# A change to a kernel

A Trainium2 kernel in raw Bass. Each change is traced through the code before it is run; then its result is given, and at the end why.

## The inputs

From the reference program:

~~~python
D_MODEL = 1024
BATCH = 1
SEQ = 512
DEPTH = 1
DEC_BATCH = 1
DEC_SEQ = 64
PAST_LEN = 512
CHUNK = 64
N_META = 16
EPS = 1e-6
ATT_HEADS = 8
ATT_KV_HEADS = 4
ATT_HEAD_DIM = 64
ATT_GROUP = ATT_HEADS // ATT_KV_HEADS
ATT_WIDTH = ATT_HEADS * ATT_HEAD_DIM
ATT_KV_WIDTH = ATT_KV_HEADS * ATT_HEAD_DIM
Q_BLOCK = 128
FORGET_BIAS_INIT = 3.0
HG_HEADS = 4
HG_KEY_DIM = 128
HG_VAL_DIM = 128
HG_KEY_WIDTH = HG_HEADS * HG_KEY_DIM
HG_VAL_WIDTH = HG_HEADS * HG_VAL_DIM
MIX_WIDTH = ATT_WIDTH + HG_VAL_WIDTH
IN_SPLITS = (ATT_WIDTH, ATT_KV_WIDTH, ATT_KV_WIDTH, ATT_HEADS,
             HG_KEY_WIDTH, HG_KEY_WIDTH, HG_VAL_WIDTH, HG_VAL_WIDTH)
IN_OFFSETS = tuple(int(o) for o in np.cumsum((0,) + IN_SPLITS))
IN_WIDTH = IN_OFFSETS[-1]
PEER_HEADS = 8
PEER_N_KEYS = 128
PEER_N_EXPERTS = PEER_N_KEYS * PEER_N_KEYS
PEER_TOPK = 16
PEER_HALF = 128
PEER_QUERY_DIM = 2 * PEER_HALF
PEER_TOKEN_BLOCK = 256
kernel_name = "fox_hgrn2_peer_streaming_step"
def setup_inputs(seed: int = 0) -> dict:
    key = jax.random.key(seed)
    ks = jax.random.split(key, 19)
    f32 = jnp.float32
    def nrm(k, shape, scale):
        return jax.random.normal(k, shape, f32) * scale
    return {
        "x_prompt": nrm(ks[0], (BATCH, SEQ, D_MODEL), 1.0),
        "x_sample": nrm(ks[1], (DEC_BATCH, DEC_SEQ, D_MODEL), 1.0),
        "cache_k": nrm(ks[2], (DEPTH, DEC_BATCH, PAST_LEN, ATT_KV_HEADS, ATT_HEAD_DIM), 1.0),
        "cache_v": nrm(ks[3], (DEPTH, DEC_BATCH, PAST_LEN, ATT_KV_HEADS, ATT_HEAD_DIM), 1.0),
        "cache_logf": jax.nn.log_sigmoid(FORGET_BIAS_INIT + nrm(ks[4], (DEPTH, DEC_BATCH, PAST_LEN, ATT_HEADS), 1.0)),
        "state_hgrn": nrm(ks[5], (DEPTH, DEC_BATCH, HG_HEADS, HG_KEY_DIM, HG_VAL_DIM), 0.5),
        "meta_tokens": nrm(ks[6], (N_META, D_MODEL), 1.0),
        "w_in": nrm(ks[7], (DEPTH, D_MODEL, IN_WIDTH), D_MODEL ** -0.5),
        "b_forget": FORGET_BIAS_INIT + nrm(ks[8], (DEPTH, ATT_HEADS), 0.1),
        "hg_lb_logits": nrm(ks[9], (DEPTH + 1, HG_KEY_WIDTH), 0.5),
        "hg_norm_gain": 1.0 + nrm(ks[10], (DEPTH, HG_VAL_WIDTH), 0.02),
        "w_out": nrm(ks[11], (DEPTH, MIX_WIDTH, D_MODEL), MIX_WIDTH ** -0.5),
        "norm1_gain": 1.0 + nrm(ks[12], (DEPTH, D_MODEL), 0.02),
        "norm2_gain": 1.0 + nrm(ks[13], (DEPTH, D_MODEL), 0.02),
        "peer_w_query": nrm(ks[14], (DEPTH, D_MODEL, PEER_HEADS * PEER_QUERY_DIM), D_MODEL ** -0.5),
        "peer_sub_keys": nrm(ks[15], (DEPTH, PEER_HEADS, 2, PEER_N_KEYS, PEER_HALF), PEER_HALF ** -0.5),
        "peer_expert_u": nrm(ks[16], (DEPTH, PEER_N_EXPERTS, D_MODEL), D_MODEL ** -0.5),
        "peer_expert_v": nrm(ks[17], (DEPTH, PEER_N_EXPERTS, D_MODEL), PEER_HEADS ** -0.5),
        "final_norm_gain": 1.0 + nrm(ks[18], (D_MODEL,), 0.02),
    }
def setup_inputs(seed=0):
    import zlib
    import numpy as np
    out = dict(_drawn_inputs(seed))
    spreads = {}
    factors = {'cache_logf': 10.075, 'hg_norm_gain': 3.152, 'final_norm_gain': 8.407, 'norm2_gain': 3.485}
    for name, (base, spread) in spreads.items():
        noise = np.random.default_rng([zlib.crc32(name.encode()), seed]).standard_normal(out[name].shape)
        drawn = base * np.exp(spread * noise) if base else spread * noise
        out[name] = __import__('jax').numpy.asarray(drawn.astype(out[name].dtype))
    for name, factor in factors.items():
        out[name] = (out[name] * factor).astype(out[name].dtype)
    return out
~~~

## The kernel

This version passes the check below. Parts that the changes do not touch are left out, as marked.

~~~python
from contextlib import ExitStack
import concourse.bass as bass
from concourse import mybir
F32 = mybir.dt.float32
I32 = mybir.dt.int32
U32 = mybir.dt.uint32
ALU = mybir.AluOpType
ACT = mybir.ActivationFunctionType
AX_X = mybir.AxisListType.X
P = 128
D = 1024
DC = D // P
EPS = 1e-6
N_META = 16
N_SAMPLE = 64
SEQ = 512
PAST = 512
TILES = 1 + SEQ // P
HEADS = 8
KV_HEADS = 4
KV_W = 256
HD = 64
HG = 4
HK = 128
HW = HG * HK
IN_W = 3080
FG0 = 1024
GROUP_COLS = [0, 512, 1032, 1544, 2056, 2568]
G_Q, G_KV, G_HQ, G_HF, G_HI, G_HGATE = range(6)
FIRST_ORDER = [G_HQ, G_HF, G_HI, G_HGATE, G_Q, G_KV]
LATER_ORDER = [G_HQ, G_HF, G_HGATE, G_KV, G_Q, G_HI]
SQ, SK, SV, SLF, SHQ, SHK, SHL, SHI, SHG = 0, 512, 768, 1024, 1032, 1544, 2056, 2568, 3080
ST_W = 3592
PH = 8
NKEY = 128
TOPK = 16
SLOTS = PH * TOPK
GROUP = 16
S_GROUPS = SLOTS // 2 // GROUP
T_GROUPS = SLOTS // GROUP
GROUPS = S_GROUPS + (TILES - 1) * T_GROUPS
RING = 17
RING_D = 8
STRIP, QUAD = 32, 4
TABLES = 3
PARTS = TILES - 2
WO_RING = 5
LEVELS = [64, 32, 16, 8, 4, 2, 1]
NL = len(LEVELS)
NEG = -1e30
DOT_PLACES = [("start", 8)] + [(f"head{h}", 7) for h in range(HEADS)] + [
    ("levels", 5), ("masks", 5), ("gram1", 4), ("gram2", 4), ("out", 14), ("rows", 32)]
LEFT_PLACES = [("start", 2)] + [(f"head{h}", 2) for h in range(HEADS)] + [
    ("levels", 1), ("masks", 1), ("gram1", 1), ("gram2", 1)]
NEXT_PLACES = [("top", 10)]
LATER = TILES - 1
ITEM_PLACES = [(f"sum{b}", 1) for b in range(3, 6)] + [("start", 1)] + [
    (f"head{h}", 1) for h in range(HEADS)] + [(f"meta{h}", 1) for h in range(HEADS)] + [
    ("levels", 2), ("masks", 1), ("gram1", 1), ("gram2", 1), ("norm", 0), ("out", 0)]
LATER_STORES = 10
ITEMS = 1 + len(GROUP_COLS) * LATER
SCALE = HD ** -0.5
META0 = 64
META1 = META0 + N_META
PROMPT_KEYS = N_META + SEQ
SAMPLE_KEYS = PAST + N_SAMPLE
C_ID, C_FOLD, C_TRI, C_TRIS, C_MASK, C_IOTA = 0, 128, 256, 384, 512, 640
C_LEV = C_IOTA + TOPK
def build(nc, x_prompt, x_sample, cache_kt, cache_v, cache_logf, state_hgrn, meta_tokens, w_in,
# ... lines 70 to 73 left out
    with ExitStack() as ctx:
        def sb(name, shape, dt=F32):
            return ctx.enter_context(nc.sbuf_tensor(name, shape, dt))
        def sem(name):
            return ctx.enter_context(nc.semaphore(name))
        PA, PB, PC, PD = [ctx.enter_context(nc.psum_tensor(n, [P, D], F32)) for n in ("PA", "PB", "PC", "PD")]
        staged = nc.dram_tensor("staged", (LATER, P, ST_W), F32, kind="Internal").ap()
        y_dram = nc.dram_tensor("y_dram", (PARTS, P, D), F32, kind="Internal").ap()
        sums_dram = nc.dram_tensor("sums_dram", (HEADS, SAMPLE_KEYS + PROMPT_KEYS), F32, kind="Internal").ap()
        x1_dram = nc.dram_tensor("x1_dram", (TILES, P, D), F32, kind="Internal").ap()
        arena = sb("arena", [P, (RING + DC) * D])
        x_all = arena[:, 0:LATER * D].rearrange("p (t n) -> p t n", n=D)
        xt_all = arena[:, LATER * D:2 * LATER * D].rearrange("p (t n) -> p t n", n=D)
        buf_e, buf_f, _, _, buf_a, buf_b, buf_c, buf_d = (
            arena[:, i * LATER * 512:(i + 1) * LATER * 512].rearrange("p (t n) -> p t n", n=512) for i in range(8))
        w_ring = [arena[:, first:first + DC * 512].rearrange("p (c n) -> p c n", n=512)
                  for first in (2 * DC * D, 2 * DC * D + DC * 512, 2 * LATER * D, 2 * LATER * D + DC * 512)]
        w_query_sb = arena[:, DC * D:2 * DC * D].rearrange("p (c n) -> p c n", c=DC)
        ring = [arena[:, n * D:(n + 1) * D] for n in [*range(2 * DC, DC + RING), *range(DC)]]
        consts = sb("consts", [P, C_LEV])
        level_masks = sb("level_masks", [P, (NL + 1) * P], mybir.dt.bfloat16)
        ident = consts[:, C_ID:C_ID + P]
# ... lines 96 to 100 left out
        dots_all = sb("dots_all", [P, GROUPS * GROUP])
# ... lines 102 to 155 left out
        staged_act, staged_dve, stored, dve_step, act_step = (sem(n) for n in (
            "staged_act", "staged_dve", "stored", "dve_step", "act_step"))
# ... lines 158 to 175 left out
        b_in, u_free, gelu_done, wgt_done = (sem(n) for n in (
            "b_in", "u_free", "gelu_done", "wgt_done"))
# ... lines 178 to 182 left out
        w_late_in = [sem("w_late_in0"), sem("w_late_in1")]
        w_fg_in, x_later_in, later_ready, later_turned, later_evac = (sem(n) for n in (
            "w_fg_in", "x_later_in", "later_ready", "later_turned", "later_evac"))
        hq_stored = sem("hq_stored")
        item_done, item_evac, item_sigmoid, pool_step, later_done = (sem(n) for n in (
            "item_done", "item_evac", "item_sigmoid", "pool_step", "later_done"))
        later_abs, later_ln, later_hf, later_hf_ln, first_stored, v_in_later = (sem(n) for n in (
            "later_abs", "later_ln", "later_hf", "later_hf_ln", "first_stored", "v_in_later"))
        row_in = [sem(f"row_in{i}") for i in range(RING)]
        wo_in = [sem(f"wo_in{i}") for i in range(WO_RING)]
        def problems(t):
            if t:
                return [(0, P, k_prompt, N_META + P * t, [(0, N_META)] + [(N_META + P * b, P) for b in range(t)])]
            past = [(P * b, P) for b in range(PAST // P)]
            return [(0, N_SAMPLE, k_sample, SAMPLE_KEYS, past + [(PAST, N_SAMPLE)]),
                    (META0, N_META, k_prompt, N_META, [(0, N_META)])]
        def value_rows(t, q0, block, n, g):
            cols = slice(HD * g, HD * (g + 1))
            if t or q0 == META0:
                return v_pr[0:n, block, cols]
            if block < PAST // P:
                return rows_t[:, KV_W * block + HD * g:KV_W * block + HD * (g + 1)]
            return act[0:n, SV + HD * g:SV + HD * (g + 1)]
        def sums_in_of(t):
            return 4 + (1 + t if t else 0)
        def heads_before(t):
            return HEADS * sum(len(problems(i)) for i in range(t))
        def first_level(t):
            return 0 if t else 1
        def ends(t):
            return [(0, 0, P, PB[:, HW:2 * HW])] if t else [(1, 0, N_SAMPLE, PC), (0, META0, N_META, PB)]
        def ends_before(t):
            return sum(len(ends(i)) for i in range(t))
        item_plan, sigmoid_plan, n_items, last_items = {}, {}, 0, []
        for place, n in ITEM_PLACES:
            item_plan[place] = list(range(n_items, n_items + n))
            sigmoid_plan[place] = last_items
            n_items, last_items = n_items + n, item_plan[place]
        assert n_items == ITEMS
        def group_of(item):
            return (item - 1) // LATER, (item - 1) % LATER
        def with_sigmoid(g):
            return LATER_ORDER[g] in (G_HQ, G_HF, G_HGATE)
        w_slot = [0, 1, 2, 3, 0, 1, 0, 1]
        w_fills = [1, 1, 1, 1, 2, 2, 3, 3]
        def w_group(n):
            first = GROUP_COLS[(FIRST_ORDER + LATER_ORDER)[n]]
            return w_in[0, :, first:first + 512].rearrange("(c p) n -> p c n", p=P)
        def top_heads(t):
            return PH if t else PH // 2
        def columns_of(t):
            first = (S_GROUPS + T_GROUPS * (t - 1)) * GROUP
            return range(first, first + SLOTS) if t else range(SLOTS // 2)
        def strips_of(t):
            return QUAD if t else N_SAMPLE // STRIP
        def value_column(t, n):
            strips = strips_of(t)
            return n % strips, n % strips * STRIP + n // strips
        def blocks_of(t):
            for c in range(strips_of(t)):
                for q in range(P // STRIP):
                    row, col = (c * STRIP, q * STRIP) if t else (q // 2 * N_SAMPLE + c * STRIP, q % 2 * STRIP)
                    yield row, col, q * STRIP, c * STRIP
        def values_before(t):
            return SLOTS // 2 + SLOTS * (t - 1) if t else 0
        def value_of(n):
            return (0, n) if n < SLOTS // 2 else (1 + (n - SLOTS // 2) // SLOTS, (n - SLOTS // 2) % SLOTS)
        dots_at, values_at = {}, {}
# ... lines 251 to 274 left out
        order, u_place, v_place = [], {}, {}
# ... lines 276 to 283 left out
                    for n in of_values[i * QUAD:(i + 1) * QUAD]:
                        v_place[n] = len(order)
                        order.append((t, None, n))
        h2_dots = PC
        def turned_psum(t, i):
            if t < TILES - 1:
                return PB[:, i * P:(i + 1) * P]
            return PB[:, (i - 1) * P:i * P] if i else PA[:, 5 * P:6 * P]
        def attended(t):
            return PB[:, HW:2 * HW] if t else PC[:, 0:HW]
        def gram_psum(t, h):
            return PA if t else (PA, PB)[h % 2]
        def recurrent(t):
            return PB[:, 0:HW] if t else PC[:, HW:2 * HW]
        def score_psum(a, n):
            return PA[:, 0:n] if n > 512 else PA[:, 512 * (a % 2):512 * (a % 2) + n]
        def halves(ap, n, m):
            return ap.rearrange("p (a two m) -> p a two m", two=2, m=m)
        block = ctx.enter_context(nc.Block())
        @block.sync
        def _(sp):
# ... lines 305 to 339 left out
            for of_sample, of_prompt, at, n in ((new_k_sample, new_k_prompt, SK, KV_W),
                                                (new_v_sample, new_v_prompt, SV, KV_W),
                                                (new_logf_sample, new_logf_prompt, SLF, HEADS)):
                sp.dma_start(of_sample, act[0:N_SAMPLE, at:at + n]).then_inc(first_stored, 16)
                sp.dma_start(of_prompt[0:N_META], act[META0:META1, at:at + n]).then_inc(first_stored, 16)
            meta = SAMPLE_KEYS + N_META
            q_sums = qa[64:65, :].rearrange("p (h q) -> p h q", h=HEADS)
            sp.wait_ge(sums_ready, 1)
            sp.dma_start(sums_dram[:, 0:meta], sums_first).then_inc(sums_stored, 16)
            sp.wait_ge(sums_stored, 16)
            sp.wait_ge(cleared, 7)
# ... lines 351 to 353 left out
            sp.wait_ge(sums_ready, 2)
            sp.dma_start(sums_dram[:, meta:meta + SEQ], sums_later).then_inc(sums_stored, 16)
            sp.wait_ge(sums_stored, 32)
            sp.dma_start(k_prompt[96:97, :, N_META:PROMPT_KEYS], sums_dram[:, meta:meta + SEQ].unsqueeze(0)).then_inc(sums_in, 16)
            for t in range(TILES):
                if t:
# ... lines 360 to 363 left out
                    if t == 1:
                        sp.wait_ge(stored, 16 * LATER_STORES)
                        sp.wait_ge(hq_stored, 16)
                    sp.dma_start(act[:, :], staged[t - 1]).then_inc(act_in, 16)
                sp.wait_ge(at_ready, HG * (t + 1))
                if t:
                    sp.dma_start(xm, x_prompt[0, (t - 1) * P:t * P, :]).then_inc(x2_in, 16)
                else:
                    sp.dma_start(xm[0:N_SAMPLE, :], x_sample[0]).then_inc(x2_in, 16)
                    sp.dma_start(xm[META0:META1, :], meta_tokens).then_inc(x2_in, 16)
                def load_w_out(c):
                    slot, src = c % WO_RING, w_out[0] if c < DC else peer_w_query[0, :, D:2 * D]
                    sp.dma_start(w_out_sb[:, slot, :], src[c % DC * P:(c % DC + 1) * P, :]).then_inc(wo_in[slot], 16)
                sp.wait_ge(ho_done, HG * (t + 1))
                for c in range(WO_RING):
# ... lines 379 to 425 left out
        def _(pool):
            def gather_u(k, slot, arrived):
                pool.indirect_dma_start(slot, None, peer_expert_u[0],
                                        bass.IndirectOffsetOnAxis(ap=idx_all[:, k:k + 1], axis=0)
                                        ).then_inc(arrived, 16)
            def gather_v(t, n, slot, arrived):
                k = t % TABLES * SLOTS + value_column(t, n)[1]
                pool.indirect_dma_start(slot, None, peer_expert_v[0],
                                        bass.IndirectOffsetOnAxis(ap=idx_v[:, k:k + 1], axis=0)
                                        ).then_inc(arrived, 16)
# ... lines 436 to 442 left out
            def link(ins):
                steps[0] += 1
                ins.then_inc(pool_step, 1)
                pool.wait_ge(pool_step, steps[0])
            def store(at, src, n=512):
                pool.dma_start(staged.rearrange("t p n -> p t n")[:, :, at:at + n], src).then_inc(stored, 16)
            def to_prompt(out, src):
                pool.dma_start(out[N_META:N_META + SEQ].rearrange("(t p) n -> p t n", p=P), src).then_inc(stored, 16)
            def load_w_query(c):
                pool.dma_start(w_query_sb[:, c, :], peer_w_query[0, c * P:(c + 1) * P, 0:D]).then_inc(wq_in, 16)
            pool.wait_ge(lb_in, 48)
            pool.wait_ge(item_evac, 1)
            link(pool.tensor_tensor(later_u, later_u, b_fg.unsqueeze(1).to_broadcast([P, LATER, HEADS]), ALU.add))
            link(pool.tensor_scalar(later_a, later_u, 0.0, None, ALU.max))
# ... lines 457 to 461 left out
            store(SLF, later_f, HEADS)
            to_prompt(new_logf_prompt, later_f)
            for g, group in enumerate(LATER_ORDER):
                pool.wait_ge(item_done, 1 + LATER * (g + 1))
                n = len(GROUP_COLS) + g + 2
                if n < 2 * len(GROUP_COLS):
                    pool.dma_start(w_ring[n % 2], w_group(n)).then_inc(w_late_in[n % 2], 16)
                if with_sigmoid(g):
                    pool.wait_ge(item_sigmoid, LATER * (g + 1))
                pool.wait_ge(item_evac, 1 + LATER * (g + 1))
                if group == G_HQ:
                    pool.tensor_tensor(buf_a, buf_a, buf_b, ALU.mult).then_inc(later_done, 1)
                    pool.wait_ge(later_done, 1)
                    pool.dma_start(staged.rearrange("t p n -> p t n")[:, :, SHQ:SHQ + 512], buf_a).then_inc(hq_stored, 16)
                elif group == G_HF:
                    per_tile = [P, LATER, HW]
# ... lines 478 to 482 left out
                elif group == G_HGATE:
                    pool.tensor_tensor(buf_e, buf_e, buf_f, ALU.mult).then_inc(later_done, 1)
                    pool.wait_ge(later_done, 2)
                    store(SHG, buf_e)
# ... lines 487 to 492 left out
                elif group == G_Q:
                    pool.wait_ge(stored, 16 * (LATER_STORES - 2))
                    pool.wait_ge(hq_stored, 16)
                    for c in range(2, DC):
                        load_w_query(c)
                    store(SQ, buf_f)
                else:
                    store(SHI, buf_a)
            pool.wait_ge(stored, 16 * LATER_STORES)
            for c in range(2):
                load_w_query(c)
            pool.dma_start(v_pr[:, 1:TILES, :], staged.rearrange("t p n -> p t n")[:, :, SV:SV + KV_W]
                           ).then_inc(v_in_later, 16)
            def slot_free(i):
                if i < RING:
                    return
                _, k, n = order[i - RING]
                if k is not None:
                    pool.wait_ge(u_free, k + 1)
                else:
                    pool.wait_ge(v_free, n + 1)
            n_chosen = 0
            for i, (t, k, n) in enumerate(order):
                if t != n_chosen:
                    n_chosen = t
                    pool.wait_ge(chosen, t)
                slot_free(i)
                if k is not None:
                    gather_u(k, ring[i % RING], row_in[i % RING])
                else:
                    gather_v(*value_of(n), ring[i % RING], row_in[i % RING])
        @block.scalar
        def _(eng):
            steps = [0]
            def link(ins):
                steps[0] += 1
                ins.then_inc(act_step, 1)
                eng.wait_ge(act_step, steps[0])
            roots = [0]
            def inverse_root(n):
                roots[0] += 1
                eng.wait_ge(square_ready, roots[0])
                link(eng.activation(rstd[:, 0:n], ss[:, 0:n], ACT.Ln))
                eng.activation(rstd[:, 0:n], rstd[:, 0:n], ACT.Exp, scale=-0.5).then_inc(root_ready, 1)
            inverse_root(1)
            eng.wait_ge(tr_done, 1)
            eng.activation(h2[:, :], PA[:, :], ACT.Copy).then_inc(ht_evac, 1)
            eng.wait_ge(lb_less, 1)
            eng.activation(lb, lb, ACT.Exp).then_inc(lb_exp, 1)
# ... lines 542 to 545 left out
            def later_evac_of(t):
                eng.wait_ge(later_turned, t + 1)
                eng.activation(xt_all[:, t, :], PA[:, :], ACT.Copy).then_inc(later_evac, 1)
            eng.wait_ge(proj_done, 1)
            eng.activation(w2[:, 0:512], PC[:, 0:512], ACT.Exp, scale=-1.0).then_inc(e_done, 1)
            eng.wait_ge(proj_done, 2)
            eng.activation(w2[:, 512:1024], PC[:, 512:1024], ACT.Exp, scale=-1.0).then_inc(e_done, 1)
            eng.wait_ge(proj_done, 3)
            eng.activation(act[:, SHI:SHI + 512], PD[:, 0:512], ACT.Copy).then_inc(staged_act, 1)
            later_evac_of(0)
            eng.wait_ge(proj_done, 4)
# ... lines 557 to 560 left out
            eng.wait_ge(proj_done, 5)
            eng.activation(act[:, SQ:SQ + 512], PB[:, 0:512], ACT.Copy).then_inc(staged_act, 1)
            later_evac_of(2)
            eng.wait_ge(proj_done, 6)
            eng.activation(act[:, SK:SK + 512], PB[:, 512:1024], ACT.Copy).then_inc(staged_act, 1)
            later_evac_of(3)
            def item_evacs(t, place):
                if t:
                    return
                for n in item_plan[place]:
                    eng.wait_ge(item_done, n + 1)
                    psum = PD[:, 512 * (n % 2):512 * (n % 2) + 512]
                    if n == 0:
                        eng.activation(later_u, psum[:, 0:LATER * HEADS].rearrange("p (t n) -> p t n", n=HEADS),
                                       ACT.Copy).then_inc(item_evac, 1)
                        continue
                    g, i = group_of(n)
                    group = LATER_ORDER[g]
                    if i == 0 and group == G_KV:
                        eng.wait_ge(later_done, 1)
                    if i == 0 and group == G_Q:
                        eng.wait_ge(later_done, 2)
                    if i == 0 and group == G_HI:
                        eng.wait_ge(hq_stored, 16)
                    raw = {G_HQ: buf_a, G_HGATE: buf_e, G_KV: buf_b, G_Q: buf_f, G_HI: buf_a}.get(group)
                    e = {G_HQ: buf_b, G_HF: buf_c, G_HGATE: buf_f}.get(group)
                    if raw is not None:
                        last = eng.activation(raw[:, i, :], psum, ACT.Copy)
                    if e is not None:
                        last = eng.activation(e[:, i, :], psum, ACT.Exp, scale=-1.0)
                    last.then_inc(item_evac, 1)
                    if group == G_HQ and i == 0:
                        eng.wait_ge(later_abs, 1)
                        link(eng.activation(later_e, later_a, ACT.Exp, scale=-1.0))
                        eng.activation(later_e, later_e, ACT.Ln, bias=1.0).then_inc(later_ln, 1)
                    if group == G_HGATE and i == LATER - 1:
                        eng.wait_ge(later_hf, 1)
                        eng.activation(buf_c, buf_c, ACT.Ln).then_inc(later_hf_ln, 1)
            def strip_weights(t):
                eng.wait_ge(wgt_done, t + 1)
                first = columns_of(t)[0]
                for row, col, to_row, to_col in blocks_of(t):
                    last = eng.activation(gate_all[to_row:to_row + STRIP, first + to_col:first + to_col + STRIP],
                                          dots_all[row:row + STRIP, first + col:first + col + STRIP], ACT.Copy)
                link(last)
            def diagonal(t, n, at):
                k = columns_of(t)[0] + value_column(t, n)[1]
                return eng.activation(diag_v[:, at * STRIP:(at + 1) * STRIP], consts[:, C_FOLD:C_FOLD + STRIP], ACT.Copy,
                                      scale=gate_all[:, k:k + 1])
            def diagonals(t, place):
                for n in values_at.get((t, place), ()):
                    tile, i = value_of(n)
                    if n == 0:
                        eng.wait_ge(stored, 16 * LATER_STORES)
                    if i == 0:
                        strip_weights(tile)
                    if n >= RING_D:
                        eng.wait_ge(v_free, n - RING_D + 1)
                    diagonal(tile, i, n % RING_D).then_inc(vdiag_done, 1)
            def gelu(t):
                cols = columns_of(t)
                eng.wait_ge(u_free, cols[-1] + 1)
                eng.activation(dots_all[:, cols[0]:cols[-1] + 1], dots_all[:, cols[0]:cols[-1] + 1],
                               ACT.Gelu).then_inc(gelu_done, 1)
            for t in range(TILES):
                eng.wait_ge(qk_turned, t + 1)
                if t == 0:
                    eng.wait_ge(cleared, 7)
                eng.activation(qa[0:HD, :], PA[0:HD, :], ACT.Copy, scale=SCALE).then_inc(q_ready, 1)
                for b in range(LATER - 1, 6):
                    item_evacs(t, f"sum{b}")
                diagonals(t, "start")
                item_evacs(t, "start")
                def exponentials(a, q, h):
                    _, m, _, n, _ = q
                    eng.wait_ge(sc_max, a + 1)
                    if a >= 2:
                        eng.wait_ge(pt_done, a - 1)
                    eng.activation(w1[0:m, D * (a % 2):D * (a % 2) + n], score_psum(a, n)[0:m, :], ACT.Exp,
                                   bias=negmax[0:m, h:h + 1], accum_out=psums[0:m, h:h + 1]).then_inc(p_done, 1)
                def turned(a, q, t=t):
# ... lines 642 to 648 left out
                    if whole:
                        first = 0 if t == TILES - 1 else whole[0]
                        src = PB[:, first * P:(first + len(whole)) * P].rearrange("p (b q) -> p b q", q=P)
                        eng.activation(dst[:, whole[0]:whole[-1] + 1, 0:m], src[:, :, 0:m],
                                       ACT.Copy).then_inc(pt_evac, 1)
                    i, k = short
                    eng.activation(dst[0:k, i, 0:m], turned_psum(t, i)[0:k, 0:m], ACT.Copy).then_inc(pt_evac, 1 if whole else 2)
# ... lines 656 to 703 left out
                eng.wait_ge(wo_used, 2 * DC * (t + 1))
                eng.activation(w1[0:nq, D:2 * D], PA[0:nq, :], ACT.Copy).then_inc(pq_evac, 1)
                diagonals(t, "pq1")
                for n, psum in enumerate((PB, PA)):
                    eng.wait_ge(qt_done, 2 * t + n + 1)
                    eng.activation(queries_t[n].rearrange("p (m q) -> p m q", q=P)[:, :, 0:nq],
                                   psum[:, :].rearrange("p (m q) -> p m q", q=P)[:, :, 0:nq],
                                   ACT.Copy).then_inc(qt_evac, 1)
                if t:
                    gelu(t - 1)
# ... lines 714 to 717 left out
                if t == 0:
                    eng.wait_ge(h2_doubled, 32)
                eng.activation(h2_dots[:, :], (rows if t else h2)[:, :], ACT.Copy).then_inc(h2_copied, 1)
            diagonals(TILES, "end")
            gelu(TILES - 1)
# ... lines 723 to 727 left out
        def _(pe):
            pe.wait_ge(const_in, 16)
            def product(out, x, weights, done):
                for c in range(DC):
                    last = pe.matmul(out, x[:, c * P:(c + 1) * P], weights[:, c, :], start=(c == 0), stop=(c == DC - 1))
                last.then_inc(done, 1)
            def turn_later(t):
                pe.wait_ge(later_ready, 1)
                if t:
                    pe.wait_ge(later_evac, t)
                for c in range(DC):
                    last = pe.transpose(PA[:, c * P:(c + 1) * P], x_all[:, t, c * P:(c + 1) * P], ident)
                last.then_inc(later_turned, 1)
# ... lines 741 to 756 left out
            def later_forget_gates(i):
                if i >= LATER:
                    return
                if i == 0:
                    pe.wait_ge(staged_act, 4)
                    pe.wait_ge(staged_dve, 4)
                    pe.wait_ge(later_evac, LATER)
                for c in range(DC):
                    last = pe.matmul(PD[:, i * HEADS:(i + 1) * HEADS], xt_all[:, i, c * P:(c + 1) * P],
                                     w_fg[:, c, :], start=(c == 0), stop=(c == DC - 1))
                if i == LATER - 1:
                    last.then_inc(item_done, 1)
            def project_items(t, place):
                if t:
                    return
                for n in item_plan[place]:
                    if n >= 2:
                        pe.wait_ge(item_evac, n - 1)
                    psum = PD[:, 512 * (n % 2):512 * (n % 2) + 512]
                    if n == 0:
                        continue
                    g, i = group_of(n)
                    if i == 0 and g < 2:
                        n_load = len(GROUP_COLS) + g
                        pe.wait_ge(w_in_in[w_slot[n_load]], 16 * w_fills[n_load])
                    elif i == 0:
                        pe.wait_ge(w_late_in[g % 2], 16 * (g // 2))
                    product(psum, xt_all[:, i, :], w_ring[g % 2], item_done)
            def weighted_quads(psum, t, place):
                for n in values_at.get((t, place), ())[::QUAD]:
                    tile, first = value_of(n)
                    strips = strips_of(tile)
                    if n == 0:
                        pe.wait_ge(item_evac, ITEMS)
                    if first == 0 and 0 < tile < TILES - 1:
                        pe.wait_ge(y_part_ready, tile)
                    for i in range(QUAD):
                        at = v_place[n + i]
                        pe.wait_ge(row_in[at % RING], 16 * (at // RING + 1))
                    pe.wait_ge(vdiag_done, n + QUAD)
                    for half in range(2):
                        for i in range(QUAD):
                            c, at = (first + i) % strips, (n + i) % RING_D
                            ins = pe.matmul(psum[c * STRIP:(c + 1) * STRIP, half * 512:(half + 1) * 512],
                                            diag_v[:, at * STRIP:(at + 1) * STRIP],
                                            ring[v_place[n + i] % RING][:, half * 512:(half + 1) * 512],
                                            start=(first + i < strips), stop=(first + i >= strips * (STRIP - 1)))
                            if half:
                                ins.then_inc(v_free, 1)
# ... lines 806 to 852 left out
                def turn_probs(a, q):
                    q0, m, _, _, blocks = q
                    pe.wait_ge(p_done, a + 1)
                    if a:
                        pe.wait_ge(pt_evac, 2 * a)
                    for i, (k0, k) in enumerate(blocks):
                        p0 = D * (a % 2) + k0
                        last = pe.transpose(turned_psum(t, i)[0:k, 0:m], w1[0:m, p0:p0 + k], ident[0:m, 0:m])
                    last.then_inc(pt_done, 1)
                def values(a, q, h):
                    q0, m, _, _, blocks = q
                    pe.wait_ge(pt_evac, 2 * (a + 1))
                    for i, (k0, k) in enumerate(blocks):
                        at = D * (a % 2) + i * P
                        last = pe.matmul(attended(t)[0:m, h * HD:(h + 1) * HD], w2[0:k, at:at + m],
                                         value_rows(t, q0, i, k, h // (HEADS // KV_HEADS)),
                                         start=(i == 0), stop=(i == len(blocks) - 1))
                    last.then_inc(o_done, 1)
# ... lines 871 to 926 left out
                def outputs(h):
                    pe.wait_ge(at_ready, HG * t + h + 1)
                    m = P if t else N_SAMPLE
                    out = recurrent(t)[:, h * HK:(h + 1) * HK]
                    pe.matmul(out, w1[:, D + HW + h * P:D + HW + (h + 1) * P],
                              act[:, SHI + h * HK:SHI + (h + 1) * HK], start=True, stop=False, skip_group_check=True)
                    pe.matmul(out[0:m, :], lev[:, (NL + 1) * HW + h * HK:(NL + 1) * HW + h * HK + m],
                              state[:, 0 if t else 1, h * HK:(h + 1) * HK], start=False, stop=True,
                              skip_group_check=True).then_inc(ho_done, 1)
# ... lines 936 to 960 left out
                def streamed(c, out, n):
                    slot = c % WO_RING
                    per_tile = len(range(slot, 2 * DC, WO_RING))
                    pe.wait_ge(wo_in[slot], 16 * (per_tile * t + c // WO_RING + 1))
                    for half in range(2):
                        last = pe.matmul(out[:, half * 512:(half + 1) * 512], rows_t[:, c % DC * P:c % DC * P + n],
                                         w_out_sb[:, slot, half * 512:(half + 1) * 512],
                                         start=(c % DC == 0), stop=(c % DC == DC - 1))
                    last.then_inc(wo_used, 1)
                    return last
# ... lines 971 to 1013 left out
        def _(eng):
            steps = [0]
            def link(ins):
                steps[0] += 1
                ins.then_inc(dve_step, 1)
                eng.wait_ge(dve_step, steps[0])
            roots = [0]
            def inverse_root(n, width):
                roots[0] += 1
                x, y, z = ss[:, 0:n], rstd[:, 0:n], newton[:, 0:n]
                eng.tensor_scalar(x, x, 1.0 / width, EPS, ALU.mult, ALU.add).then_inc(square_ready, 1)
                eng.wait_ge(root_ready, roots[0])
                link(eng.tensor_tensor(z, y, y, ALU.mult))
                link(eng.tensor_tensor(z, z, x, ALU.mult))
                link(eng.tensor_scalar(z, z, -0.5, 1.5, ALU.mult, ALU.add))
                link(eng.tensor_tensor(y, y, z, ALU.mult))
            def mean_square(src, scratch):
                link(eng.tensor_tensor_reduce(scratch, src, src, 1.0, 0.0, ALU.mult, ALU.add, ss[:, 0:1]))
                inverse_root(1, D)
# ... lines 1033 to 1065 left out
            def sigmoid(e):
                link(eng.tensor_scalar(e, e, 1.0, None, ALU.add))
                link(eng.reciprocal(e, e))
# ... lines 1069 to 1083 left out
            eng.tensor_copy(level_masks[:, :], w1[:, 0:(NL + 1) * P]).then_inc(masks_ready, 1)
            eng.wait_ge(masks_ready, 1)
            def item_sigmoids(t, place):
                if t:
                    return
                for n in sigmoid_plan[place]:
                    if n == 0 or not with_sigmoid(group_of(n)[0]):
                        continue
                    g, i = group_of(n)
                    e = {G_HQ: buf_b, G_HF: buf_c, G_HGATE: buf_f}[LATER_ORDER[g]][:, i, :]
                    eng.wait_ge(item_evac, n + 1)
                    link(eng.tensor_scalar(e, e, 1.0, None, ALU.add))
                    eng.reciprocal(e, e).then_inc(item_sigmoid, 1)
            def dot(slot, out, free):
                eng.scalar_tensor_tensor(out=slot, in0=slot, scalar=1.0, in1=h2_dots[:, :], op0=ALU.mult,
                                         op1=ALU.mult, accum_out=out).then_inc(free, 1)
            def some_dots(t, place):
                for k in dots_at.get((t, place), ()):
                    if k == columns_of(t - 1)[0]:
                        eng.wait_ge(h2_copied, t)
                    at = u_place[k]
                    eng.wait_ge(row_in[at % RING], 16 * (at // RING + 1))
                    dot(ring[at % RING], dots_all[:, k:k + 1], u_free)
            def weights(t):
                cols = columns_of(t)
                eng.wait_ge(gelu_done, t + 1)
                w = dots_all[:, cols[0]:cols[-1] + 1]
                eng.tensor_tensor(w, w, gate_all[:, cols[0]:cols[-1] + 1], ALU.mult).then_inc(wgt_done, 1)
            for t in range(TILES):
# ... lines 1113 to 1243 left out
                eng.tensor_tensor(rows[:, HW:2 * HW], o, act[:, SHG:SHG + HW], ALU.mult).then_inc(mix_ready, 1)
                some_dots(t, "out")
                item_sigmoids(t, "out")
                if t == 0:
                    eng.wait_ge(item_done, ITEMS)
                eng.wait_ge(wo_used, 2 * DC * t + DC)
                eng.wait_ge(x2_in, 16 * (t + 2))
                n = P if t else META1
# ... lines 1252 to 1265 left out
                scores = [(PB, PA)[i // PH][:, (i % PH) * NKEY:(i % PH + 1) * NKEY] for i in range(2 * ph)]
                def sixteen(values, left, val, idx, read=None):
                    n = len(values)
                    for i in range(n):
# ... lines 1270 to 1327 left out
            def finish(t0, t1):
                for t in range(t0, t1):
                    x1 = x1_all[:, t * D:(t + 1) * D]
                    y = y_part[:, t, :] if t < PARTS else (PD, PA)[t - PARTS][:, :]
                    link(eng.tensor_tensor(x1, x1, y, ALU.add))
                    link(eng.tensor_tensor_reduce(rows_t[:, :], x1, x1, 1.0, 0.0, ALU.mult, ALU.add, ss[:, t - t0:t - t0 + 1]))
                inverse_root(t1 - t0, D)
                for t in range(t0, t1):
                    x1 = x1_all[:, t * D:(t + 1) * D]
                    eng.scalar_tensor_tensor(out=x1, in0=x1, scalar=rstd[:, t - t0:t - t0 + 1], in1=rows[:, :],
                                             op0=ALU.mult, op1=ALU.mult).then_inc(y_ready, 1)
# ... lines 1339 to 1345 left out
def constant_columns():
    import numpy as np
    r = np.arange(P)
    s, t = r[:, None], r[None, :]
    upper = (s <= t)
    cols = [s == t, (s % STRIP == t) & (t < STRIP), upper, upper & (s // 64 == t // 64),
            np.where(t <= s, 0.0, NEG), np.broadcast_to(np.arange(TOPK)[None, :], (P, TOPK))]
    for m in LEVELS:
        cols.append((s // (2 * m) == t // (2 * m)) & (s // m % 2 == 0) & (t // m % 2 == 1))
    cols.append(s == t)
    return np.concatenate([np.asarray(c, np.float32) for c in cols], axis=1)
_OUTS = [("y_prompt", (1, SEQ, D)), ("y_sample", (1, N_SAMPLE, D)),
# ... lines 1358 to 1361 left out
def kernel(x_prompt, x_sample, cache_k, cache_v, cache_logf, state_hgrn, meta_tokens, w_in, b_forget,
# ... lines 1363 to 1367 left out
    def plain(a):
        return np.ascontiguousarray(np.asarray(a))
# ... lines 1370 to 1384 left out
    args = {n: nc.dram_tensor(n, a.shape, F32, kind="ExternalInput").ap() for n, a in arrays.items()}
    for n, shape in _OUTS:
        args[n] = nc.dram_tensor(n, shape, F32, kind="ExternalOutput").ap()
# ... lines 1388 to 1394 left out
~~~

## The check

Each version is built for the chip and then run in the instruction-level simulator with its race detector on. The run must end, and the outputs must be finite and agree with the reference within bounds. A version can fail by a data race, a semaphore race, a deadlock, NaN or inf, wrong values, a read of memory that it has not written, or a refusal by the build. The simulator fills memory that was never written with NaN and refuses most reads of bytes that still belong to an earlier tile.

## Change 1, to the kernel above

~~~diff
--- before.py
+++ after.py
@@ -54,11 +54,13 @@
     ("levels", 1), ("masks", 1), ("gram1", 1), ("gram2", 1)]
 NEXT_PLACES = [("top", 10)]
 LATER = TILES - 1
-ITEM_PLACES = [(f"sum{b}", 1) for b in range(3, 6)] + [("start", 1)] + [
-    (f"head{h}", 1) for h in range(HEADS)] + [(f"meta{h}", 1) for h in range(HEADS)] + [
-    ("levels", 2), ("masks", 1), ("gram1", 1), ("gram2", 1), ("norm", 0), ("out", 0)]
+ITEM_PLACES = [(0, place, n) for place, n in [(f"sum{b}", 1) for b in range(3, 6)] + [("start", 1)] + [
+    (f"head{h}", 1) for h in range(5)] + [(f"meta{h}", 1) for h in range(5)] + [
+    ("levels", 2), ("masks", 1), ("gram1", 1), ("gram2", 1)]] + [(1, f"head{h}", 1) for h in range(6)]
 LATER_STORES = 10
 ITEMS = 1 + len(GROUP_COLS) * LATER
+N_LATE = 2 * (LATER - 1)
+FIRST_RING = 5
 SCALE = HD ** -0.5
 META0 = 64
 META1 = META0 + N_META
@@ -89,7 +91,8 @@
         w_ring = [arena[:, first:first + DC * 512].rearrange("p (c n) -> p c n", n=512)
                   for first in (2 * DC * D, 2 * DC * D + DC * 512, 2 * LATER * D, 2 * LATER * D + DC * 512)]
         w_query_sb = arena[:, DC * D:2 * DC * D].rearrange("p (c n) -> p c n", c=DC)
-        ring = [arena[:, n * D:(n + 1) * D] for n in [*range(2 * DC, DC + RING), *range(DC)]]
+        ring = [arena[:, n * D:(n + 1) * D] for n in [DC + RING - 1, *range(LATER), *range(2 * DC, 3 * DC), *range(LATER, DC)]]
+        late = [xt_all[:, 0, half * 512:(half + 1) * 512] for half in range(2)]
         consts = sb("consts", [P, C_LEV])
         level_masks = sb("level_masks", [P, (NL + 1) * P], mybir.dt.bfloat16)
         ident = consts[:, C_ID:C_ID + P]
@@ -183,7 +186,7 @@
         w_late_in = [sem("w_late_in0"), sem("w_late_in1")]
         w_fg_in, x_later_in, later_ready, later_turned, later_evac = (sem(n) for n in (
             "w_fg_in", "x_later_in", "later_ready", "later_turned", "later_evac"))
-        hq_stored = sem("hq_stored")
+        hq_stored, late_stored = sem("hq_stored"), [sem("late_stored0"), sem("late_stored1")]
         item_done, item_evac, item_sigmoid, pool_step, later_done = (sem(n) for n in (
             "item_done", "item_evac", "item_sigmoid", "pool_step", "later_done"))
         later_abs, later_ln, later_hf, later_hf_ln, first_stored, v_in_later = (sem(n) for n in (
@@ -214,13 +217,18 @@
         def ends_before(t):
             return sum(len(ends(i)) for i in range(t))
         item_plan, sigmoid_plan, n_items, last_items = {}, {}, 0, []
-        for place, n in ITEM_PLACES:
-            item_plan[place] = list(range(n_items, n_items + n))
-            sigmoid_plan[place] = last_items
-            n_items, last_items = n_items + n, item_plan[place]
+        for tile, place, n in ITEM_PLACES:
+            item_plan[tile, place] = list(range(n_items, n_items + n))
+            sigmoid_plan[tile, place] = last_items
+            n_items, last_items = n_items + n, item_plan[tile, place]
         assert n_items == ITEMS
         def group_of(item):
-            return (item - 1) // LATER, (item - 1) % LATER
+            n_first = ITEMS - N_LATE
+            if item < n_first - 2:
+                return (item - 1) // LATER, (item - 1) % LATER
+            if item < n_first:
+                return item - n_first + len(GROUP_COLS), 0
+            return len(GROUP_COLS) - 2 + (item - n_first) // (LATER - 1), 1 + (item - n_first) % (LATER - 1)
         def with_sigmoid(g):
             return LATER_ORDER[g] in (G_HQ, G_HF, G_HGATE)
         w_slot = [0, 1, 2, 3, 0, 1, 0, 1]
@@ -284,6 +292,14 @@
                     for n in of_values[i * QUAD:(i + 1) * QUAD]:
                         v_place[n] = len(order)
                         order.append((t, None, n))
+        slot_of, before, fill_of, last_in = [], [], [], {}
+        for i in range(len(order)):
+            slot = i % FIRST_RING if i < SLOTS // 2 else (i - SLOTS // 2 + FIRST_RING) % RING
+            slot_of.append(slot)
+            before.append(last_in.get(slot))
+            fill_of.append(1 + (0 if before[i] is None else fill_of[before[i]]))
+            last_in[slot] = i
+        assert all(k is not None for _, k, _ in order[0:SLOTS // 2])
         h2_dots = PC
         def turned_psum(t, i):
             if t < TILES - 1:
@@ -364,7 +380,16 @@
                     if t == 1:
                         sp.wait_ge(stored, 16 * LATER_STORES)
                         sp.wait_ge(hq_stored, 16)
+                    if t == 2:
+                        for stored_half in late_stored:
+                            sp.wait_ge(stored_half, 16 * N_LATE // 2)
                     sp.dma_start(act[:, :], staged[t - 1]).then_inc(act_in, 16)
+                if t == 1:
+                    for n in range(ITEMS - N_LATE, ITEMS):
+                        g, i = group_of(n)
+                        at = {G_Q: SQ, G_HI: SHI}[LATER_ORDER[g]]
+                        sp.wait_ge(item_evac, n + 1)
+                        sp.dma_start(staged[i, :, at:at + 512], late[n % 2]).then_inc(late_stored[n % 2], 16)
                 sp.wait_ge(at_ready, HG * (t + 1))
                 if t:
                     sp.dma_start(xm, x_prompt[0, (t - 1) * P:t * P, :]).then_inc(x2_in, 16)
@@ -446,6 +471,8 @@
                 pool.wait_ge(pool_step, steps[0])
             def store(at, src, n=512):
                 pool.dma_start(staged.rearrange("t p n -> p t n")[:, :, at:at + n], src).then_inc(stored, 16)
+            def store_first(at, src):
+                pool.dma_start(staged[0, :, at:at + 512], src).then_inc(stored, 16)
             def to_prompt(out, src):
                 pool.dma_start(out[N_META:N_META + SEQ].rearrange("(t p) n -> p t n", p=P), src).then_inc(stored, 16)
             def load_w_query(c):
@@ -462,13 +489,14 @@
             store(SLF, later_f, HEADS)
             to_prompt(new_logf_prompt, later_f)
             for g, group in enumerate(LATER_ORDER):
-                pool.wait_ge(item_done, 1 + LATER * (g + 1))
+                n_items = 1 + LATER * (g + 1) if g < len(GROUP_COLS) - 2 else ITEMS - N_LATE + g + 1 - len(GROUP_COLS)
+                pool.wait_ge(item_done, n_items)
                 n = len(GROUP_COLS) + g + 2
                 if n < 2 * len(GROUP_COLS):
                     pool.dma_start(w_ring[n % 2], w_group(n)).then_inc(w_late_in[n % 2], 16)
                 if with_sigmoid(g):
                     pool.wait_ge(item_sigmoid, LATER * (g + 1))
-                pool.wait_ge(item_evac, 1 + LATER * (g + 1))
+                pool.wait_ge(item_evac, n_items)
                 if group == G_HQ:
                     pool.tensor_tensor(buf_a, buf_a, buf_b, ALU.mult).then_inc(later_done, 1)
                     pool.wait_ge(later_done, 1)
@@ -495,18 +523,22 @@
                     pool.wait_ge(hq_stored, 16)
                     for c in range(2, DC):
                         load_w_query(c)
-                    store(SQ, buf_f)
+                    store_first(SQ, buf_f[:, 0, :])
                 else:
-                    store(SHI, buf_a)
+                    store_first(SHI, buf_a[:, 0, :])
             pool.wait_ge(stored, 16 * LATER_STORES)
             for c in range(2):
                 load_w_query(c)
             pool.dma_start(v_pr[:, 1:TILES, :], staged.rearrange("t p n -> p t n")[:, :, SV:SV + KV_W]
                            ).then_inc(v_in_later, 16)
             def slot_free(i):
-                if i < RING:
+                if i == SLOTS // 2:
+                    pool.wait_ge(item_done, ITEMS)
+                    for stored_half in late_stored:
+                        pool.wait_ge(stored_half, 16 * N_LATE // 2)
+                if before[i] is None:
                     return
-                _, k, n = order[i - RING]
+                _, k, n = order[before[i]]
                 if k is not None:
                     pool.wait_ge(u_free, k + 1)
                 else:
@@ -518,9 +550,9 @@
                     pool.wait_ge(chosen, t)
                 slot_free(i)
                 if k is not None:
-                    gather_u(k, ring[i % RING], row_in[i % RING])
+                    gather_u(k, ring[slot_of[i]], row_in[slot_of[i]])
                 else:
-                    gather_v(*value_of(n), ring[i % RING], row_in[i % RING])
+                    gather_v(*value_of(n), ring[slot_of[i]], row_in[slot_of[i]])
         @block.scalar
         def _(eng):
             steps = [0]
@@ -565,9 +597,7 @@
             eng.activation(act[:, SK:SK + 512], PB[:, 512:1024], ACT.Copy).then_inc(staged_act, 1)
             later_evac_of(3)
             def item_evacs(t, place):
-                if t:
-                    return
-                for n in item_plan[place]:
+                for n in item_plan.get((t, place), ()):
                     eng.wait_ge(item_done, n + 1)
                     psum = PD[:, 512 * (n % 2):512 * (n % 2) + 512]
                     if n == 0:
@@ -584,7 +614,11 @@
                         eng.wait_ge(hq_stored, 16)
                     raw = {G_HQ: buf_a, G_HGATE: buf_e, G_KV: buf_b, G_Q: buf_f, G_HI: buf_a}.get(group)
                     e = {G_HQ: buf_b, G_HF: buf_c, G_HGATE: buf_f}.get(group)
-                    if raw is not None:
+                    if n >= ITEMS - N_LATE:
+                        if n >= ITEMS - N_LATE + 2:
+                            eng.wait_ge(late_stored[n % 2], 16 * ((n - ITEMS + N_LATE) // 2))
+                        last = eng.activation(late[n % 2], psum, ACT.Copy)
+                    elif raw is not None:
                         last = eng.activation(raw[:, i, :], psum, ACT.Copy)
                     if e is not None:
                         last = eng.activation(e[:, i, :], psum, ACT.Exp, scale=-1.0)
@@ -767,9 +801,7 @@
                 if i == LATER - 1:
                     last.then_inc(item_done, 1)
             def project_items(t, place):
-                if t:
-                    return
-                for n in item_plan[place]:
+                for n in item_plan.get((t, place), ()):
                     if n >= 2:
                         pe.wait_ge(item_evac, n - 1)
                     psum = PD[:, 512 * (n % 2):512 * (n % 2) + 512]
@@ -792,14 +824,14 @@
                         pe.wait_ge(y_part_ready, tile)
                     for i in range(QUAD):
                         at = v_place[n + i]
-                        pe.wait_ge(row_in[at % RING], 16 * (at // RING + 1))
+                        pe.wait_ge(row_in[slot_of[at]], 16 * fill_of[at])
                     pe.wait_ge(vdiag_done, n + QUAD)
                     for half in range(2):
                         for i in range(QUAD):
                             c, at = (first + i) % strips, (n + i) % RING_D
                             ins = pe.matmul(psum[c * STRIP:(c + 1) * STRIP, half * 512:(half + 1) * 512],
                                             diag_v[:, at * STRIP:(at + 1) * STRIP],
-                                            ring[v_place[n + i] % RING][:, half * 512:(half + 1) * 512],
+                                            ring[slot_of[v_place[n + i]]][:, half * 512:(half + 1) * 512],
                                             start=(first + i < strips), stop=(first + i >= strips * (STRIP - 1)))
                             if half:
                                 ins.then_inc(v_free, 1)
@@ -1084,9 +1116,7 @@
             eng.tensor_copy(level_masks[:, :], w1[:, 0:(NL + 1) * P]).then_inc(masks_ready, 1)
             eng.wait_ge(masks_ready, 1)
             def item_sigmoids(t, place):
-                if t:
-                    return
-                for n in sigmoid_plan[place]:
+                for n in sigmoid_plan.get((t, place), ()):
                     if n == 0 or not with_sigmoid(group_of(n)[0]):
                         continue
                     g, i = group_of(n)
@@ -1102,8 +1132,8 @@
                     if k == columns_of(t - 1)[0]:
                         eng.wait_ge(h2_copied, t)
                     at = u_place[k]
-                    eng.wait_ge(row_in[at % RING], 16 * (at // RING + 1))
-                    dot(ring[at % RING], dots_all[:, k:k + 1], u_free)
+                    eng.wait_ge(row_in[slot_of[at]], 16 * fill_of[at])
+                    dot(ring[slot_of[at]], dots_all[:, k:k + 1], u_free)
             def weights(t):
                 cols = columns_of(t)
                 eng.wait_ge(gelu_done, t + 1)
@@ -1244,8 +1274,6 @@
                 eng.tensor_tensor(rows[:, HW:2 * HW], o, act[:, SHG:SHG + HW], ALU.mult).then_inc(mix_ready, 1)
                 some_dots(t, "out")
                 item_sigmoids(t, "out")
-                if t == 0:
-                    eng.wait_ge(item_done, ITEMS)
                 eng.wait_ge(wo_used, 2 * DC * t + DC)
                 eng.wait_ge(x2_in, 16 * (t + 2))
                 n = P if t else META1
~~~

### Trace

Step 1. The hunks in order.
- `ITEM_PLACES` carries a tile: 19 items in tile 0, 6 at `head0..5` of tile 1. `N_LATE` = 6, `FIRST_RING` = 5.
- `ring` is reordered over `arena`; `late` is two halves of `xt_all[:, 0]`.
- New semaphores `late_stored0/1`.
- Plans are keyed by (tile, place); `group_of` is remapped.
- `slot_of`, `before`, `fill_of` replace `% RING` arithmetic.
- SP: six stores from `late` to `staged` at t = 1, and a wait at t = 2.
- Pool: `store_first`, `n_items`, a wait at i = 64, new slots.
- ACT: late items evacuate to `late`.
- PE and DVE: plan lookups and new fills; DVE loses `wait_ge(item_done, ITEMS)`.

Step 2. Does the plan count close? Tile 0 has 3+1+5+5+2+1+1+1 = 19, tile 1 has 6, so `ITEMS` = 25 holds. `group_of`, with n_first = 19: items 1..16 give groups 0..3 with i 0..3; 17 gives (4, 0); 18 gives (5, 0); 19..21 give (4, 1..3); 22..24 give (5, 1..3). Every group and tile appears once. Groups 4 and 5 are G_Q and G_HI, so `at` is found for both.

Step 3. Arena chunks of 1024 columns: `buf_e` 0-1, `buf_f` 2-3, `xt_all` 4-7, `buf_a..d` 8-15, `w_ring[0]` 16-19, `w_ring[1]` 20-23, and 24 is spare. The new ring is 24, 0..3, 16..23, 4..7: 17 distinct chunks. `late` is chunk 4, slot 13.

Step 4. Are the weights of groups 4 and 5 present and kept? Group 4 is loaded in Pool's g = 2 pass after `item_done` 13, which is the end of group 2. Group 5 follows in the g = 3 pass after 17. Item 17 waits `w_late_in[0]` for 32, item 18 waits `w_late_in[1]` for 32. Later loads fail `n < 2 * len(GROUP_COLS)`. The weights must then survive to item 24, in chunks 16..23. The first gather there is i = 64, slot (0+5)%17 = 5, and it first runs `pool.wait_ge(item_done, ITEMS)`. That increment rides on the last matmul of item 24, so all PE reads of the weights and of `xt_all` are complete.

Step 5. Do the Pool thresholds fit? g = 4: 25-6+5-6 = 18, which is item 17; g = 5: 19, item 18. Both items are in tile 0, so the group loop does not wait for tile 1. Pool still makes ten stores on `stored`, so `16 * LATER_STORES` is met. `load_w_query` fills chunks 10..15 then 8..9; late items never write `buf_a` or `buf_f`, so the early refill does not strike them. `buf_a[:, 0, :]` is stored before c = 0, 1, by the `stored` wait.

Step 6. `late` first overwrites transposed tile 0. Its last PE reader is item 18. ACT's item 19 waits `item_done` 20, so that read is over. Halves: 19, 21, 23 use late[1]; 20, 22, 24 use late[0]. Item 21 waits `late_stored[1]` >= 16, 22 waits [0] >= 16, 23 waits [1] >= 32, 24 waits [0] >= 32. SP stores each after `item_evac` n+1. Two stores on one semaphore are never in flight together, because the second needs the evacuation that waited for the first. Each semaphore ends at 48 = 16*6//2. The Trainium skill's page on DMA warns about shared semaphores among in-flight DMAs; one semaphore per half meets that.

Step 7. Staged data. Tile 1 reads `staged[0]`, wholly written by the old stores, `hq_stored` and both `store_first`. `staged[1..3]` get SQ and SHI from SP, and t = 2 waits 48 on both semaphores before reading `staged[1]`. The late stores into `staged[1..3]` can run beside the read of `staged[0]`, but are disjoint from it.

Step 8. PSUM. Item n uses the n%2 half of PD, one bank per half. PE waits `item_evac` n-1, so item n-2 has been evacuated: item 24 waits 23. Does PD carry anything else in tile 1? The value accumulation starts only after `pe.wait_ge(item_evac, ITEMS)` at n == 0, and the printed tile 1 attention uses PA and PB, the dots PC. No printed line collides.

Step 9. Gather slots. For i < 64: slots 0..4, chunks 24 and 0..3. Chunks 0..3 held `buf_e` and `buf_f`; Pool waited `stored` 160 earlier, so their stores have landed, and ACT no longer writes them. i = 5 returns to slot 0 and waits `u_free` of entry 0. i = 63 is slot 3, fill 13. i = 64..75 take slots 5..16, fill 1; i = 76 takes slot 0 again, with `before` = 60 and fill 14. Slot 4 at i = 80 has `before` = 59. DVE and PE consume `slot_of[at]` and `16 * fill_of[at]`, the same tables. Values among the first 64 would trip the assertion; `gelu(t - 1)` runs near the end of tile 1 and values come after it, and tile 0 supplies 64 columns.

Step 10. Can Pool's stop at i = 64 close a cycle? It needs items 19..24. Those need PE and ACT at heads 0..5 of tile 1 and SP's stores. DVE's dots up to `head7` need only gathers below 64, whose slots are freed by DVE itself. SP waits only on `item_evac` in the loop, after issuing the `act` load the tile needs; its next wait, `at_ready`, comes later in the tile anyway. ACT item 21 waits for SP's store of 19, which depends on earlier evacuations only. No cycle appears.

Step 11. Tile 0 spacing. HF's last item 8 is at `head4`; its sigmoid moves to `meta0`. ACT waits `later_hf` at item 12, `meta3`, which is after `meta0`. HGATE's item 12 gets its sigmoid at `meta4`, so the count reaches 12. Late items need no sigmoid.

Step 12. The removed DVE wait would have blocked tile 0 on tile 1, so its removal is needed for progress. What did it protect? Apart from item 0, the items' matmuls touch only `xt_all`, `w_ring` and PD. Printed DVE code after it writes none of these in tile 0. Lines 1252-1265 and the partly shown `sixteen` and `scores` could; they are left out. In later tiles those chunks hold gathered rows and PD holds sums, and the printed body is shared across tiles.

Step 13. Are the places called for t = 1? The old `if t: return` guards fit calls made in every tile; the call lines are left out.

Step 14. Forecast: a pass. The riskiest new access is the gather into chunks 16..23 and 4..7 while tile 1 still projects; `pool.wait_ge(item_done, ITEMS)` with the two `late_stored` waits closes it. The remaining doubt is the removed DVE wait, where a race would be the likely form.

Verdict before the run: it passes the check (chance of passing: 82 in 100).

### Result

The version passed the check. It also gave the right result on a Trainium2 chip.

## Why change 1 passed

A near version failed with a semaphore race:

~~~text
SemaphoreRace: Activation (I-5291) waits for semaphore $206 late_stored >= 16, which can be met by SP (I-154) (incremented it to 16) and also by SP (I-156) (incremented it to 32): on hardware the wait may pass after either.
~~~

From that version to this one:

~~~diff
--- before.py
+++ after.py
@@ -187,5 +187,5 @@
         w_fg_in, x_later_in, later_ready, later_turned, later_evac = (sem(n) for n in (
             "w_fg_in", "x_later_in", "later_ready", "later_turned", "later_evac"))
-        hq_stored, late_stored = sem("hq_stored"), sem("late_stored")
+        hq_stored, late_stored = sem("hq_stored"), [sem("late_stored0"), sem("late_stored1")]
         item_done, item_evac, item_sigmoid, pool_step, later_done = (sem(n) for n in (
             "item_done", "item_evac", "item_sigmoid", "pool_step", "later_done"))
@@ -382,5 +382,6 @@
                         sp.wait_ge(hq_stored, 16)
                     if t == 2:
-                        sp.wait_ge(late_stored, 16 * N_LATE)
+                        for stored_half in late_stored:
+                            sp.wait_ge(stored_half, 16 * N_LATE // 2)
                     sp.dma_start(act[:, :], staged[t - 1]).then_inc(act_in, 16)
                 if t == 1:
@@ -389,5 +390,5 @@
                         at = {G_Q: SQ, G_HI: SHI}[LATER_ORDER[g]]
                         sp.wait_ge(item_evac, n + 1)
-                        sp.dma_start(staged[i, :, at:at + 512], late[n % 2]).then_inc(late_stored, 16)
+                        sp.dma_start(staged[i, :, at:at + 512], late[n % 2]).then_inc(late_stored[n % 2], 16)
                 sp.wait_ge(at_ready, HG * (t + 1))
                 if t:
@@ -534,5 +535,6 @@
                 if i == SLOTS // 2:
                     pool.wait_ge(item_done, ITEMS)
-                    pool.wait_ge(late_stored, 16 * N_LATE)
+                    for stored_half in late_stored:
+                        pool.wait_ge(stored_half, 16 * N_LATE // 2)
                 if before[i] is None:
                     return
@@ -615,5 +617,5 @@
                     if n >= ITEMS - N_LATE:
                         if n >= ITEMS - N_LATE + 2:
-                            eng.wait_ge(late_stored, 16 * (n - 1 - ITEMS + N_LATE))
+                            eng.wait_ge(late_stored[n % 2], 16 * ((n - ITEMS + N_LATE) // 2))
                         last = eng.activation(late[n % 2], psum, ACT.Copy)
                     elif raw is not None:
~~~

The easiest place to break is the reuse of the two `late` halves. Items 19 and 20 are evacuated with no wait on a store, because `if n >= ITEMS - N_LATE + 2` first holds at 21. SP can therefore have both stores in flight.

In the near version both incremented one `late_stored`. ACT's wait `16 * (n - 1 - ITEMS + N_LATE)` is 16 at item 21, which refills `late[1]`. The message names that wait (I-5291) and two SP increments, I-154 and I-156, likely the stores of items 19 and 20. If the increments of 20's store helped meet 16, ACT could overwrite `late[1]` while 19's store still reads it.

Now each store increments `late_stored[n % 2]`, and ACT waits on the same half for `16 * ((n - ITEMS + N_LATE) // 2)`: 16 at items 21 and 22, 32 at 23 and 24. The next store of a half follows an evacuation that waited for the previous one, so one semaphore never has two stores in flight.

The rule comes from the message, and the Trainium skill's DMA page agrees: two in-flight DMAs on one semaphore can satisfy a wait early. This version also gave the right result on a chip; the near version on a chip is not run.

The trace in hindsight. Step 6 decided it: it ran items 19 to 24, gave the waits 16, 16, 32, 32, and showed one store in flight per semaphore, which is the near version's fault avoided. Step 14 ranked the gather into the reused chunks as riskier, but that gather's waits were traced too.

Steps 8, 12 and 13 rested partly on left-out lines: other users of PD, the DVE code after the removed `eng.wait_ge(item_done, ITEMS)`, and the tile 1 call sites. The passing run settles these doubts for the simulator. The chip's right result shows no harm from them in that run.

To carry over. When a change stores through two alternating buffers, check whether stores from both can be in flight on one semaphore; a wait that frees one buffer then needs a semaphore belonging to that buffer, unless it counts both stores.
